# A change to a kernel

A Trainium2 kernel in raw Bass. Each change is traced through the code before it is run; then its result is given, and at the end why.

## The inputs

From the reference program:

~~~python
D_MODEL = 1024
BATCH = 1
SEQ = 256
DEPTH = 1
DEC_BATCH = 8
DEC_SEQ = 16
PAST_LEN = 512
CHUNK = 64
EPS = 1e-6
DN_HEADS = 4
DN_HEAD_DIM = 128
DN_WIDTH = DN_HEADS * DN_HEAD_DIM
DN_CONV = 4
SC_WIDTH = 256
SC_CONV = 3
MEM_LEN = 256
MEM_HEADS = 4
MEM_HEAD_DIM = 64
MEM_WIDTH = MEM_HEADS * MEM_HEAD_DIM
MIX_WIDTH = DN_WIDTH + SC_WIDTH + MEM_WIDTH
N_BRANCH = 3
IN_WIDTH = 4 * DN_WIDTH + 2 * DN_HEADS + 3 * SC_WIDTH + MEM_WIDTH + N_BRANCH * D_MODEL
N_EXPERTS = 32
TOP_K = 4
D_FF = D_MODEL
SWIGLU_ALPHA = 1.702
SWIGLU_LIMIT = 7.0
kernel_name = 'hybrid_deltanet_shortconv_mem_moe_stream_step'
~~~

The reference program's inputs, by name, type and shape:

~~~text
x_prompt: float32 [1, 256, 1024]
x_sample: float32 [8, 16, 1024]
mem_prompt: float32 [1, 256, 1024]
state_dn: float32 [1, 8, 4, 128, 128]
state_dn_conv: float32 [1, 8, 3, 1536]
state_sc_conv: float32 [1, 8, 2, 256]
cache_mem_k: float32 [1, 8, 256, 4, 64]
cache_mem_v: float32 [1, 8, 256, 4, 64]
w_in: float32 [1, 1024, 6152]
dn_conv_w: float32 [1, 4, 1536]
dn_A_log: float32 [1, 4]
dn_dt_bias: float32 [1, 4]
dn_norm_w: float32 [1, 128]
sc_conv_w: float32 [1, 3, 256]
mem_norm_w: float32 [1, 1024]
w_mem_kv: float32 [1, 1024, 512]
w_br: float32 [1, 1024, 1024]
w_o: float32 [1, 1024, 1024]
norm1_w: float32 [1, 1024]
norm2_w: float32 [1, 1024]
w_router: float32 [1, 1024, 32]
b_router: float32 [1, 32]
w_gate: float32 [1, 32, 1024, 1024]
b_gate: float32 [1, 32, 1024]
w_up: float32 [1, 32, 1024, 1024]
b_up: float32 [1, 32, 1024]
w_down: float32 [1, 32, 1024, 1024]
b_down: float32 [1, 32, 1024]
final_norm_w: float32 [1024]
~~~

## The kernel

This version passes the check below. Parts that the changes do not touch are left out, as marked.

~~~python
from contextlib import ExitStack
import concourse.bass as bass
import numpy as np
from concourse import mybir
P = 128
F32 = mybir.dt.float32
F32R = mybir.dt.float32r
BF16 = mybir.dt.bfloat16
I32 = mybir.dt.int32
ALU = mybir.AluOpType
ACT = mybir.ActivationFunctionType
AX = mybir.AxisListType
EPS = 1e-6
HEADS = 4
CAP = 64
LIMIT = 7.0
ALPHA = 1.702
LEVELS = (1, 2, 4, 8, 16, 32)
CONST_COLS = {}
_at = 0
for _name, _n in (
    ("ident", P), ("ones", P), ("upto_prompt", P), ("upto_sample", P), ("block_prompt", P), ("block_sample", P),
# ... lines 23 to 26 left out
CONST_WIDTH = _at
# ... lines 28 to 31 left out
    def put(name, value):
        a, n = CONST_COLS[name]
        table[:, a:a + n] = value
# ... lines 35 to 47 left out
def build(nc, A):
    D = A["x_prompt"].shape[2]
    KT8 = D // P
    E = A["w_router"].shape[2]
    TILES = 3
    TOK = TILES * P
    NSEQ = A["x_sample"].shape[0]
    LS = A["x_sample"].shape[1]
    MAX_OVER = TOK * 4 // CAP
    NQKV = 12
    LP = 3 + 256
    WP = LP + NSEQ * (3 + LS)
    SP2 = 2 + 256
    WS = SP2 + NSEQ * (2 + LS)
    TRUNK_PIECES = 17
    LAST_TRUNK = [max(n for n in range(TRUNK_PIECES) if n % 4 == s) for s in range(4)]
    ctx = ExitStack()
    with ctx:
        def sb(name, shape, dt=F32):
            return ctx.enter_context(nc.sbuf_tensor("sb_" + name, shape, dt))
        def sem(name):
            return ctx.enter_context(nc.semaphore("s_" + name))
# ... lines 70 to 74 left out
        def lay(name, shape, dt=F32, over=None, skip=0):
            words = int(np.prod(shape[1:]))
            words = (words + 7) // 8 * 8
            if over is None:
                at[name] = cursor[0]
                cursor[0] += words
                assert cursor[0] <= slab_words, (name, cursor[0])
            else:
                at[name] = at[over] + skip
            return nc.alloc_sbuf_tensor_at("sb_" + name, shape, dt, offset=slab_at + 4 * at[name])
        ring = lay("ring", [P, 6, 4096])
        h = lay("h", [P, TILES, D])
        r1 = lay("r1", [P, NQKV * WP])
        xn = lay("xn", [P, 3072])
        rq = lay("rq", [P, 4608])
        dg = lay("dg", [P, HEADS, TOK])
        sbb = lay("sbb", [P, 2, TOK])
        sp = lay("sp", [P, 2, WS])
        qm = lay("qm", [P, 2048])
        kvp = lay("kvp", [P, 2, 512])
        wk = lay("wk", [P, 2048])
        mq = lay("mq", [P, 2, TOK])
        st = lay("st", [P, HEADS, P])
        cw = lay("cw", [P, 12 * 28 + 2 * 19])
        co = lay("co", [P, 12 * 27 + 2 * 18])
# ... lines 100 to 102 left out
        norms = lay("norms", [P, 3 * KT8 + 1])
# ... lines 104 to 126 left out
        ps = ctx.enter_context(nc.psum_tensor("ps", [P, 8 * 512], F32))
        def bank(b, n=1):
            return ps[:, b * 512:(b + n) * 512]
        def const(name):
            a, n = CONST_COLS[name]
            return cst[:, a:a + n]
        ident = const("ident")
        ones = const("ones")
        def piece(slot):
            return ring[:, slot, :].rearrange("p (t n) -> p t n", t=KT8)
        rd = ring[:, 4:6, :].rearrange("p a n -> p (a n)")
# ... lines 138 to 145 left out
        qkv = rq[:, :].rearrange("p (c n) -> p c n", c=NQKV)
# ... lines 147 to 150 left out
        conv_acc = wk[:, 0:WP]
        cT = wk[:, 512:1280].rearrange("p (c n) -> p c n", c=2)
        hT = wk[:, 1280:2048].rearrange("p (c n) -> p c n", c=2)
        sq4 = r1[:, 0:1536].rearrange("p (c n) -> p c n", c=4)
        nr4 = r1[:, 1536:3072].rearrange("p (c n) -> p c n", c=4)
        cor = qm[0:27, 0:1536]
        kc = rd[:, 0:4096].rearrange("p (s m n) -> p s m n", s=NSEQ, m=2)
        vc = rd[:, 4096:8192].rearrange("p (s m n) -> p s m n", s=NSEQ, m=2)
        kT = r1[:, 0:4608].rearrange("p (b s m) -> p b s m", b=2, s=9)
        qmv = qm[:, :].rearrange("p (s b n) -> p s b n", s=NSEQ, b=2)
# ... lines 161 to 163 left out
        def t4(region, k):
            return region[:, k * 512:(k + 1) * 512].rearrange("p (h n) -> p h n", h=HEADS)
        gb, dTm, dec, eB, Am, Dm, Fm, Ym, Em = (t4(r1, k) for k in range(9))
        qkT, qd, bk, kd, bv, nwk, um, uT = (t4(rd, 8 + k) for k in range(8))
        oS, osq = t4(wk, 0), t4(wk, 1)
        umask = wk[:, 1024:2048].rearrange("p (s v) -> p s v", s=NSEQ)
        EARLY = 10
        FILL = (2, 2, 4)
        early_at = nc.alloc_sbuf_tensor_at("sb_early", [P, EARLY * TOK], F32, offset=slab_at + 4 * at["sp"])
        early = early_at[:, :].rearrange("p (k n) -> p k n", k=EARLY)
        assert at["sp"] + EARLY * TOK <= at["wk"]
        mg = rq[:, 0:3072].rearrange("p (t n) -> p t n", t=KT8)
        sig = wk[:, 0:1536].rearrange("p (a n) -> p a n", a=4)
        x2 = xn[:, :].rearrange("p (a n) -> p a n", a=3)
        x2T = r1[:, 0:3072].rearrange("p (t n) -> p t n", t=KT8)
        w2b = r1[:, 3072:4096]
# ... lines 180 to 191 left out
        def stream(kind, n):
            if isinstance(n, int) and n < E:
                return {"gate": max(12 * n - 4, 0), "up": 12 * n + 4, "down": 12 * n + (12 if n < E - 1 else 8)}[kind]
            return {"gate": 12 * n - 4, "up": 12 * n + 4, "down": 12 * n + 12}[kind]
        def stream_over(kind, n):
            return 12 * n + {"gate": 0, "up": 4, "down": 8}[kind]
        MATS = ("gate", "up", "down")
        names = """cst x_in mem_in rows_in vec_in wab_in kc_in vc_in st_in rout_in bdn_in
            ss rt5 rs5 xs xtr xT cwtr cwT wabstep pj pjev pads conv silu sc_in sc_done
            sq nsum nadd nsqrt norm co cotr cor kv_out corout
            ktr kT qm sc soft pexp pn ptr pT pv ym
            gates gcum gex gbr cumb dexp dmul kk kkev tok tokev lv Fready Yready Gready wkt nwk u uev utr uready oT oev osum onorm snew st_upd um yd st_all
            ab abx abl abg early earlyout
            gp gz gsig mrg wo hadd ss2 rt2 x2 x2tr x2T lgm lgx sel posm posx brt bT gtr gT bdm  overx
            P xg xhi xlo gev gT2 hg sgm uout uT2 hf hhi hlo yev pgt gsc pgtev acc accrd hi lo used
            fw_in fss frt fo fout out tabs""".split()
        S = {n: sem(n) for n in dict.fromkeys(names)}
# ... lines 209 to 230 left out
        def _(sp_):
            dma = sp_.dma_start
            def through(n):
                if n in (7, 8):
                    sp_.wait_ge(S["early"], 4 * (n - 6))
                elif n < 7:
                    sp_.wait_ge(S["pj"], 2 + 4 * n + (1 if n >= 4 else 0))
                elif n < 15:
                    sp_.wait_ge(S["gz"], 12 * ((n - 7) // 4) + min(4 * ((n - 7) % 4) + 4, 12))
                else:
                    sp_.wait_ge(S["wo"], 3 * (n - 14))
            def trunk_piece(n):
                if n >= 4:
                    through(n - 4)
                dma(piece(n % 4), trunk[n]).then_inc(loaded[n % 4], 16)
# ... lines 246 to 268 left out
            dma(kc, A["cache_mem_k"][0].rearrange("s (m p) h d -> p s m (h d)", p=P)).then_inc(S["kc_in"], 16)
            dma(vc, A["cache_mem_v"][0].rearrange("s (m p) h d -> p s m (h d)", p=P)).then_inc(S["vc_in"], 16)
            for n in range(5, 11):
                trunk_piece(n)
            sp_.wait_ge(S["cor"], 4)
            dma(outs[3][0, 0], cor[0:3, :]).then_inc(S["corout"], 16)
            dma(outs[8][0].rearrange("s r c -> (s r) c"), cor[3:27, :]).then_inc(S["corout"], 16)
            dma(outs[4][0, 0], scor[0:2, :]).then_inc(S["out"], 16)
            dma(outs[9][0].rearrange("s r c -> (s r) c"), scor[2:18, :]).then_inc(S["out"], 16)
            sp_.wait_ge(S["ktr"], 9)
            dma(states, A["state_dn"][0].rearrange("s h k v -> k s h v")).then_inc(S["st_in"], 16)
            trunk_piece(11)
            sp_.wait_ge(S["st_all"], 1)
            dma(outs[2][0, 0].rearrange("h k v -> k h v"), st[:, :, :]).then_inc(S["out"], 16)
            trunk_piece(12)
            sp_.wait_ge(S["st_all"], 2)
            dma(outs[7][0].rearrange("s h k v -> k s h v"), states).then_inc(S["out"], 16)
            for n in range(13, TRUNK_PIECES):
                trunk_piece(n)
            sp_.wait_ge(S["mrg"], EARLY)
            dma(wr, A["w_router"][0].rearrange("(p t) e -> p t e", t=KT8)).then_inc(S["rout_in"], 16)
            dma(br, A["b_router"].partition_broadcast(P).rearrange("p o e -> p (o e)")).then_inc(S["rout_in"], 16)
            sp_.wait_ge(S["mrg"], 24)
            dma(w2b, A["norm2_w"].partition_broadcast(P).rearrange("p o d -> p (o d)")).then_inc(S["rout_in"], 16)
            dma(bd, A["b_down"][0]).then_inc(S["bdn_in"], 16)
            for k, name in enumerate(("b_gate", "b_up")):
                dma(brow[:, k, :, :], A[name][0].rearrange("(r e) (f p) -> (e f) r p", r=2, p=P)).then_inc(S["bdn_in"], 16)
            weights = {"gate": wg, "up": wu, "down": wd}
            def matrix(kind, expert, free=None):
                for k in range(2):
                    if free is not None:
                        sp_.wait_ge(S["used"], free + 2 * k)
                    s = 2 * MATS.index(kind) + k
                    src = weights[kind][bass.ds(expert, 1), :, 4 * k:4 * k + 4, :]
                    dma(ring[:, s, :], src.rearrange("e p t n -> p (e t) n")).then_inc(loaded[s], 16)
# ... lines 304 to 338 left out
        LEVEL_STEPS = [sum(len(tile_levels[u]) - 1 for u in range(t)) for t in range(TILES + 1)]
        @block.tensor
        def _(pe):
            mm = nc.tensor.matmul
            def tr(out, in_, n=P):
                return nc.tensor.transpose(out, in_, ident[0:n, 0:n])
# ... lines 345 to 360 left out
            def step_start(q):
                if q >= 8:
                    pe.wait_ge(S["pjev"], q - 7)
# ... lines 364 to 388 left out
                    q += 1
            assert q == 27
            pe.wait_ge(S["pjev"], 27)
            for g in range(2):
                pe.wait_ge(S["sq"], g + 1)
                if g:
                    pe.wait_ge(S["nadd"], g)
                for c in range(4):
                    last = mm(bank(c)[:, 0:TOK], ones, sq4[:, c, :], start=True, stop=True)
                last.then_inc(S["nsum"], 1)
            pe.wait_ge(S["co"], 2)
            for c in range(12):
                last = tr(bank(4 + c // 4)[0:27, (c % 4) * P:(c % 4 + 1) * P], cov[:, c, :])
# ... lines 402 to 404 left out
                last = tr(bank(7)[0:18, c * P:(c + 1) * P], scov[:, c, :])
            last.then_inc(S["cotr"], 1)
            pe.wait_ge(S["kc_in"], 16)
            pe.wait_ge(S["nadd"], 2)
            pe.wait_ge(S["cor"], 4)
            for s in range(9):
                if s >= 8:
                    pe.wait_ge(S["kT"], s - 7)
                for b in range(2):
                    for m in range(2):
                        src = kc[:, s, m, b * P:(b + 1) * P] if s < 8 else kvp[:, m, b * P:(b + 1) * P]
                        last = tr(bank(s % 8)[:, (2 * b + m) * P:(2 * b + m + 1) * P], src)
                last.then_inc(S["ktr"], 1)
            pe.wait_ge(S["kT"], 9)
            pe.wait_ge(S["qm"], 1)
            pe.wait_ge(S["vc_in"], 16)
            for t in range(TILES):
                if t >= 1:
                    pe.wait_ge(S["ym"], t)
                for hh in range(4):
                    o = bank(2 * t + hh % 2)[:, (hh // 2) * 256:(hh // 2) * 256 + 256]
                    rows = slice(64 * (hh % 2), 64 * (hh % 2) + 64)
                    if t < 2:
                        last = mm(o, mq[rows, hh // 2, t * P:(t + 1) * P], kT[rows, hh // 2, 8, :], start=True, stop=True)
# ... lines 429 to 473 left out
            for t in range(TILES):
# ... lines 475 to 539 left out
                else:
# ... lines 541 to 548 left out
                    last.then_inc(S["u"], 1)
                    pe.wait_ge(S["utr"], 1)
                    for hh in range(HEADS):
                        last = tr(bank(2)[:, hh * P:(hh + 1) * P], uT[:, hh, :])
                    last.then_inc(S["u"], 1)
                    pe.wait_ge(S["uev"], 5)
                    for hh in range(HEADS):
                        o = bank(0)[:, hh * P:(hh + 1) * P]
                        for s in range(NSEQ):
                            c = slice(s * LS, (s + 1) * LS)
                            mm(o[:, c], states[:, s, hh, :], qd[:, hh, c], start=(s == 0), stop=False,
                               skip_group_check=True)
                        mm(o, um[:, hh, :], qkT[:, hh, :], start=False, stop=True, skip_group_check=True)
                    for hh in range(HEADS):
                        pe.wait_ge(S["um"], hh + 1)
                        if hh:
                            pe.wait_ge(S["st_upd"], 4 + hh)
                        for k in range(2):
                            last = mm(bank(6 + k), kd[:, hh, :], umask[:, 4 * k:4 * k + 4, :].rearrange("p s v -> p (s v)"),
                                      start=True, stop=True)
                        last.then_inc(S["snew"], 1)
                pe.wait_ge(S["oev"], t + 1)
                pe.wait_ge(S["earlyout"], filled[0] // KT8)
                last = mm(bank(1), ones, osq.rearrange("p h n -> p (h n)"), start=True, stop=True)
                last.then_inc(S["osum"], 1)
            pe.wait_ge(S["yd"], 3)
            k = 0
            branches = ((0, 4, dg), (4, 2, sbb), (6, 2, mq))
            for half in range(2):
                for b, (k0, kn, src) in enumerate(branches):
                    for c in range(4):
                        if k >= 4:
                            pe.wait_ge(S["mrg"], k - 3)
                        n = 7 + 4 * half + b
                        pe.wait_ge(loaded[n % 4], 16 * (n // 4 + 1))
                        w = piece(n % 4)
                        if k >= EARLY:
# ... lines 586 to 642 left out
            def gather(m, half, slots=2):
                pe.wait_ge(S["P"], m + 1)
                for t in range(4 * half, 4 * half + 4):
                    for a in range(TILES):
                        for k in range(3):
                            last = mm(bank(6, 2)[:, t * P:t * P + slots * CAP], split[:, k, a, t::KT8],
                                      onehot[:, a, 0:slots, 0:CAP],
                                      start=(a == 0 and k == 0), stop=(a == TILES - 1 and k == 2))
                last.then_inc(S["xg"], 1)
            def product(kind, q0, b, x):
                for j in range(halves):
                    pe.wait_ge(S["lo"], q0 + j + 1)
                    lo_part = w_lo[:, 2 * MATS.index(kind) + j // 2, 2048 * (j % 2):2048 * (j % 2) + 2048]
                    for i in range(2):
                        k = 2 * j + i
                        for c in range(2):
                            cols = slice(1024 * i + 512 * c, 1024 * i + 512 * c + 512)
                            mm(bank(b + c), x[:, k, :], w_hi[j][:, cols], start=(k == 0), stop=False)
                            last = mm(bank(b + c), x[:, k, :], lo_part[:, cols], start=False, stop=(k == 7))
                    last.then_inc(S["used"], 1)
            def turned(b, src, done):
                for f in range(8):
                    last = mm(bank(b)[:, f * CAP:(f + 1) * CAP], src[:, f * P:(f + 1) * P], const("fold"), start=True, stop=True)
                last.then_inc(done, 1)
            def gate_turned(n):
                pe.wait_ge(S["gev"], n + 1)
                turned(4, g_sb, S["gT2"])
            def up_turned(n):
                pe.wait_ge(S["uout"], n + 1)
                turned(5, u_sb, S["uT2"])
            def slots_turned(i, b, e):
                for a in range(TILES):
                    mm(bank(b)[:, a * P:(a + 1) * P], onehot[:, a, i, :], ident_b[:, :], start=True, stop=True)
                for a in range(TILES):
                    for k in range(3):
                        last = mm(bank(b)[:, TOK:TOK + 1], onehot[:, a, i, :], gate3[:, a, k, bass.ds(e, 1)],
                                  start=(a == 0 and k == 0), stop=(a == TILES - 1 and k == 2))
                last.then_inc(S["pgt"], 1)
            def scatter(m, a, items=2):
                for k in range(2):
                    pe.wait_ge(S["accrd"], 6 * m + 2 * a + k)
                    for i in range(items):
                        last = mm(bank(6 + k), pgT[:, i, a * P:(a + 1) * P], y_sb[:, i, 512 * k:512 * k + 512],
                                  start=(i == 0), stop=(i == items - 1))
                    last.then_inc(S["acc"], 1)
# ... lines 688 to 758 left out
        def _(act):
            f = nc.scalar.activation
            own = [0]
            def link(ins):
                own[0] += 1
                ins.then_inc(S["tabs"], 1)
                act.wait_ge(S["tabs"], own[0])
# ... lines 766 to 774 left out
            def xp_sample(c):
                return xp[:, c, LP:WP].rearrange("p (s k) -> p s k", k=3 + LS)[:, :, 3:3 + LS]
            act.wait_ge(S["cwtr"], 1)
            f(cw[:, :], bank(2)[:, 0:374], ACT.Copy).then_inc(S["cwT"], 1)
            def silu(c):
                act.wait_ge(S["conv"], c + 1)
                f(qkv[:, c, 0:256], conv_acc[:, 0:256], ACT.Silu)
                f(qkv[:, c, 256:TOK].rearrange("p (s k) -> p s k", k=LS),
                  conv_acc[:, LP:WP].rearrange("p (s k) -> p s k", k=3 + LS)[:, :, 0:LS], ACT.Silu).then_inc(S["silu"], 1)
# ... lines 784 to 803 left out
                last.then_inc(S["pjev"], 1)
                if 4 <= q < 4 + NQKV:
                    silu(q - 4)
            act.wait_ge(S["silu"], NQKV)
            act.wait_ge(S["co"], 1)
            for g in range(2):
                if g:
                    act.wait_ge(S["nsum"], g)
                f(sq4, qkv[:, 4 * g:4 * g + 4, :], ACT.Square).then_inc(S["sq"], 1)
                act.wait_ge(S["nadd"], g + 1)
                f(nr4, nr4, ACT.Sqrt).then_inc(S["nsqrt"], 1)
            for k in range(3):
                act.wait_ge(S["cotr"], k + 1)
                f(cor[:, 512 * k:512 * k + 512], bank(4 + k)[0:27, :], ACT.Copy).then_inc(S["cor"], 1)
# ... lines 818 to 823 left out
            act.wait_ge(S["ab"], 2)
            f(small[:, 128:140], small[:, 128:140], ACT.Ln).then_inc(S["abl"], 1)
            f(small[:, 144:156], small[:, 88:100], ACT.Sigmoid).then_inc(S["abg"], 1)
            act.wait_ge(S["norm"], 2)
            for s in range(9):
                act.wait_ge(S["ktr"], s + 1)
                f(kT[:, :, s, :], bank(s % 8).rearrange("p (b m) -> p b m", b=2), ACT.Copy).then_inc(S["kT"], 1)
            for t in range(TILES):
                act.wait_ge(S["soft"], t + 1)
                if t:
                    act.wait_ge(S["ptr"], t)
                for hh in range(4):
# ... lines 836 to 848 left out
            def keep(steps):
                for k in range(kept[0], min(steps // KT8, EARLY)):
                    act.wait_ge(S["early"], k + 1)
                    f(early[:, k, :], bank(3 - 2 * (k % 2))[:, 0:TOK], ACT.Copy).then_inc(S["earlyout"], 1)
                    kept[0] += 1
            steps = 0
            for t in range(TILES):
# ... lines 856 to 873 left out
                if t < 2:
                    for b in range(2):
                        act.wait_ge(S["u"], 2 * t + b + 1)
                        f(um[64 * b:64 * b + 64, :, :], bank(5)[64 * b:64 * b + 64, :].rearrange("p (h n) -> p h n", h=4),
                          ACT.Copy).then_inc(S["uev"], 1)
                    act.wait_ge(S["snew"], 2 * t + 2)
                else:
                    act.wait_ge(S["u"], 5)
                    f(uT, bank(5).rearrange("p (h n) -> p h n", h=4), ACT.Copy).then_inc(S["utr"], 1)
                    act.wait_ge(S["u"], 6)
                    f(um, bank(2).rearrange("p (h n) -> p h n", h=4), ACT.Copy).then_inc(S["uev"], 1)
                    act.wait_ge(S["snew"], 5)
                f(oS, bank(0).rearrange("p (h n) -> p h n", h=4), ACT.Copy)
                f(osq, bank(0).rearrange("p (h n) -> p h n", h=4), ACT.Square).then_inc(S["oev"], 1)
                act.wait_ge(S["onorm"], 2 * t + 1)
                f(osq, osq, ACT.Sqrt).then_inc(S["onorm"], 1)
            act.wait_ge(S["yd"], 3)
            for k in range(24):
                if k >= EARLY:
# ... lines 893 to 895 left out
                src = bank(2 * (k % 4))[:, 0:TOK] if k >= EARLY else early[:, k, :]
                f(sig[:, k % 4, :], src, ACT.Sigmoid).then_inc(S["gsig"], 1)
            act.wait_ge(S["hadd"], 6)
            for t in range(TILES):
# ... lines 900 to 913 left out
            def hi(kind, n, q0, j, free=True):
                s = 2 * MATS.index(kind) + j // 2
                act.wait_ge(loaded[s], 16 * len(range(s, TRUNK_PIECES, 4)) * (s < 4) + 16 + 16 * n)
                if free:
                    act.wait_ge(S["used"], q0 + j - 3)
                f(w_hi[j][:, :], ring[:, s, 2048 * (j % 2):2048 * (j % 2) + 2048], ACT.Copy).then_inc(S["hi"], 1)
            def x_hi(m, items=2):
                act.wait_ge(S["xg"], 2 * m + 2)
                f(xparts[:, 0:items, :, 0:CAP],
                  bank(6, 2).rearrange("p (t i c) -> p i t c", t=KT8, i=2)[:, 0:items], ACT.Copy).then_inc(S["xhi"], 1)
            def g_out(n, q0):
                act.wait_ge(S["used"], q0 + halves)
                f(g_sb[:, :], bank(0, 2), ACT.Copy).then_inc(S["gev"], 1)
            def u_out(n, q0):
                act.wait_ge(S["used"], q0 + halves)
                f(u_sb[:, :], bank(2, 2), ACT.Copy).then_inc(S["uout"], 1)
            def y_out(n, q0, i):
                act.wait_ge(S["used"], q0 + halves)
                f(y_sb[:, i, :], bank(2, 2), ACT.Copy).then_inc(S["yev"], 1)
            def slots_out(n, i, b):
                act.wait_ge(S["pgt"], n + 1)
                f(gs[:, i:i + 1], bank(b)[:, TOK:TOK + 1], ACT.Copy).then_inc(S["gsc"], 1)
                act.wait_ge(S["gsc"], n + 1)
                f(pgT[:, i, :], bank(b)[:, 0:TOK], ACT.Copy, scale=gs[:, i:i + 1]).then_inc(S["pgtev"], 1)
            def sigmoid(n):
                act.wait_ge(S["hg"], n + 1)
                f(sg, hg, ACT.Sigmoid, scale=ALPHA).then_inc(S["sgm"], 1)
            def h_hi(n):
                act.wait_ge(S["hf"], n + 1)
                f(hparts[:, :, 0:CAP], hu.rearrange("p (f c) -> p f c", f=8), ACT.Copy).then_inc(S["hhi"], 1)
# ... lines 944 to 1007 left out
        def _(dve):
            v = nc.vector
            own = [0]
            def link(ins):
                own[0] += 1
                ins.then_inc(vlink, 1)
                dve.wait_ge(vlink, own[0])
# ... lines 1015 to 1076 left out
            for c in range(2):
                last = v.tensor_copy(scov[:, c, 2:18].rearrange("p (s k) -> p s k", k=2),
                                     sp[:, c, SP2:WS].rearrange("p (s k) -> p s k", k=2 + LS)[:, :, LS:LS + 2])
            last.then_inc(S["co"], 1)
            for g in range(2):
                dve.wait_ge(S["nsum"], g + 1)
                if g:
                    dve.wait_ge(S["norm"], g)
                v.tensor_scalar(nr4, bank(0, 4).rearrange("p (c n) -> p c n", c=4)[:, :, 0:TOK], EPS, None,
                                ALU.add).then_inc(S["nadd"], 1)
                dve.wait_ge(S["nsqrt"], g + 1)
                link(v.reciprocal(nr4, nr4))
                v.scalar_tensor_tensor(out=qkv[:, 4 * g:4 * g + 4, :], in0=qkv[:, 4 * g:4 * g + 4, :],
                                       scalar=(float(P) ** -0.5 if g == 0 else 1.0), in1=nr4, op0=ALU.mult,
                                       op1=ALU.mult).then_inc(S["norm"], 1)
            lgt = small[:, 64:88].rearrange("p (a k) -> p a k", a=3)
            az = small[:, 192:204].rearrange("p (a k) -> p a k", a=3)
            link(v.tensor_tensor(az, lgt[:, :, 0:4], hb[:, 4:8].unsqueeze(1).to_broadcast([P, 3, 4]), ALU.add))
# ... lines 1095 to 1097 left out
            dve.wait_ge(S["abx"], 1)
            v.tensor_scalar(small[:, 128:140], small[:, 128:140], 1.0, None, ALU.add).then_inc(S["ab"], 1)
            dve.wait_ge(S["abl"], 1)
            link(v.scalar_tensor_tensor(out=small[:, 192:204], in0=small[:, 192:204], scalar=0.0, in1=small[:, 128:140],
# ... lines 1102 to 1104 left out
                                   in1=small[:, 108:112].unsqueeze(1).to_broadcast([P, 3, 4]), op0=ALU.mult, op1=ALU.mult)
            dve.wait_ge(S["abg"], 1)
            v.tensor_copy(gv[:, :, 4:8], small[:, 144:156].rearrange("p (a k) -> p a k", a=3)).then_inc(S["gates"], 1)
            dve.wait_ge(S["corout"], 32)
            link(v.memset(qm[:, :], 0.0))
            for s in range(NSEQ):
                last = v.tensor_copy(qmv[:, s, :, s * LS:(s + 1) * LS], mq[:, :, 256 + s * LS:256 + (s + 1) * LS])
            last.then_inc(S["qm"], 1)
            for t in range(TILES):
                dve.wait_ge(S["sc"], t + 1)
                link(v.tensor_reduce(small[:, 160:164], bank(2 * t, 2).rearrange("p (h m) -> p h m", h=4), AX.X, ALU.max))
                v.tensor_scalar(small[:, 160:164], small[:, 160:164], -0.125, None, ALU.mult).then_inc(S["soft"], 1)
                dve.wait_ge(S["pexp"], t + 1)
                link(v.reciprocal(small[:, 168:172], small[:, 164:168]))
                v.tensor_tensor(prob, prob, small[:, 168:172].unsqueeze(2).to_broadcast([P, 4, 256]), ALU.mult)\
                    .then_inc(S["pn"], 1)
            dve.wait_ge(S["gates"], 1)
            dve.wait_ge(S["ym"], 3)
            b3 = lambda x: x.unsqueeze(2).to_broadcast([P, HEADS, P])
            m3 = lambda x: x.unsqueeze(1).to_broadcast([P, HEADS, P])
            for t in range(TILES):
# ... lines 1126 to 1129 left out
                v.tensor_copy(gb, b3(g)).then_inc(S["gbr"], 1)
                dve.wait_ge(S["gcum"], t + 1)
                link(v.tensor_copy(small[:, 172:176], bank(0)[:, 0:4]))
                v.tensor_tensor(small[:, 176:180], bank(0)[:, 4:8], small[:, 172:176], ALU.subtract).then_inc(S["gex"], 1)
# ... lines 1134 to 1143 left out
                v.tensor_tensor(bv, bv4(5), b3(beta), ALU.mult).then_inc(S["tokev"], 1)
# ... lines 1145 to 1152 left out
                v.tensor_tensor(Dm, m3(ident), Em, ALU.subtract).then_inc(S["lv"], 1)
                dve.wait_ge(S["lv"], LEVEL_STEPS[t] + 2 * t + 1)
                v.tensor_tensor(Em, Am, m3(const("level2")), ALU.mult).then_inc(S["dmul"], 1)
                dve.wait_ge(S["Fready"], t + 1)
                v.tensor_copy(Fm, bv4(6)).then_inc(S["lv"], 1)
                for n in range(1, len(tile_levels[t])):
                    k = LEVEL_STEPS[t] + n
                    last_level = n == len(tile_levels[t]) - 1
                    dve.wait_ge(S["Gready"], k)
                    v.tensor_tensor(Fm, Fm, bv4(6), ALU.subtract)
                    if not last_level:
                        v.tensor_tensor(Em, Am, m3(const(f"level{tile_levels[t][n + 1]}")), ALU.mult)
                    v.tensor_tensor(Dm, Dm, bv4(2), ALU.subtract).then_inc(S["lv"], 1)
                if t < 2:
                    for b in range(2):
                        k = 2 * t + b
                        dve.wait_ge(S["snew"], k + 1)
                        if k == 0:
                            v.tensor_copy(st[:, :, :], bv4(6)).then_inc(S["st_upd"], 1)
                        else:
                            for hh in range(HEADS):
                                last = v.scalar_tensor_tensor(out=st[:, hh, :], in0=st[:, hh, :],
                                                              scalar=eB[:, hh, 64 * b + 63:64 * b + 64],
                                                              in1=bv4(6 + b)[:, hh, :], op0=ALU.mult, op1=ALU.add)
                            last.then_inc(S["st_upd"], 1)
                    if t == 1:
                        dve.wait_ge(S["st_upd"], 4)
                        v.tensor_copy(small[:, 210:211], st[:, 0, 0:1]).then_inc(S["st_all"], 1)
                else:
                    dve.wait_ge(S["uev"], 5)
                    for hh in range(HEADS):
                        if hh:
                            dve.wait_ge(S["snew"], 4 + hh)
                        v.tensor_tensor(umask, um[:, hh, :].unsqueeze(1).to_broadcast([P, NSEQ, P]),
                                        const("seq").unsqueeze(2).to_broadcast([P, NSEQ, P]), ALU.mult).then_inc(S["um"], 1)
                        dve.wait_ge(S["snew"], 5 + hh)
                        for s in range(NSEQ):
                            c = s * LS + LS - 1
                            last = v.scalar_tensor_tensor(out=states[:, s, hh, :], in0=states[:, s, hh, :],
                                                          scalar=eB[:, hh, c:c + 1],
                                                          in1=bank(6 + s // 4)[:, (s % 4) * P:(s % 4 + 1) * P],
                                                          op0=ALU.mult, op1=ALU.add)
                        last.then_inc(S["st_upd"], 1)
                    dve.wait_ge(S["st_upd"], 8)
                    v.tensor_copy(small[:, 210:211], states[:, 0, 0, 0:1]).then_inc(S["st_all"], 1)
                dve.wait_ge(S["osum"], t + 1)
                v.tensor_scalar(osq, bv4(1), 1.0 / P, EPS, ALU.mult, ALU.add).then_inc(S["onorm"], 1)
                dve.wait_ge(S["onorm"], 2 * t + 2)
                link(v.reciprocal(osq, osq))
                link(v.scalar_tensor_tensor(out=oS, in0=oS, scalar=norms[:, 24:25], in1=osq, op0=ALU.mult, op1=ALU.mult))
                v.tensor_tensor(dg[:, :, cols], dg[:, :, cols], oS, ALU.mult).then_inc(S["yd"], 1)
            for k in range(24):
                half, b, c = k // 12, k // 4 % 3, k % 4
                dst = mg[:, 4 * half + c, :]
# ... lines 1207 to 1303 left out
            def place(slots):
                items = slots.shape[2]
                v.tensor_tensor(onehot[:, :, 0:items, :],
                                const("slots2").unsqueeze(1).unsqueeze(1).to_broadcast([P, 3, items, 2 * CAP]),
                                slots.unsqueeze(3).to_broadcast([P, 3, items, 2 * CAP]), ALU.is_equal).then_inc(S["P"], 1)
            def lo(kind, q0, j):
                s = 2 * MATS.index(kind) + j // 2
                cols = slice(2048 * (j % 2), 2048 * (j % 2) + 2048)
                dve.wait_ge(S["hi"], q0 + j + 1)
                v.tensor_tensor(w_lo[:, s, cols], ring[:, s, cols], w_hi[j][:, :].bitcast(F32), ALU.subtract).then_inc(S["lo"], 1)
            def x_lo(m, items=2):
                dve.wait_ge(S["xhi"], m + 1)
                for i in range(items):
                    last = v.tensor_tensor(xparts[:, i, :, CAP:2 * CAP],
                                           bank(6, 2).rearrange("p (t i c) -> p i t c", t=KT8, i=2)[:, i],
                                           xparts[:, i, :, 0:CAP].bitcast(F32), ALU.subtract)
                last.then_inc(S["xlo"], 1)
            c8 = lambda x: x.rearrange("p (f c) -> p f c", f=8)
            biased = lambda b, e: b[:, bass.ds(e * 8, 8)].unsqueeze(2).to_broadcast([P, 8, CAP])
            def gate_in(n, e):
                dve.wait_ge(S["gT2"], n + 1)
                v.tensor_tensor(c8(hg), c8(bank(4)), biased(bg, e), ALU.add).then_inc(mlink, 1)
                dve.wait_ge(mlink, 4 * n + 1)
                v.tensor_scalar(hg, hg, LIMIT, None, ALU.min).then_inc(S["hg"], 1)
            def gate_mul(n):
                dve.wait_ge(S["sgm"], n + 1)
                v.tensor_tensor(hg, hg, sg, ALU.mult).then_inc(mlink, 1)
            def up_in(n, e):
                dve.wait_ge(S["uT2"], n + 1)
                v.tensor_tensor(c8(hu), c8(bank(5)), biased(bu, e), ALU.add).then_inc(mlink, 1)
                dve.wait_ge(mlink, 4 * n + 3)
                v.tensor_scalar(hu, hu, -LIMIT, LIMIT, ALU.max, ALU.min).then_inc(mlink, 1)
                dve.wait_ge(mlink, 4 * n + 4)
                v.scalar_tensor_tensor(out=hu, in0=hu, scalar=1.0, in1=hg, op0=ALU.add, op1=ALU.mult).then_inc(S["hf"], 1)
            def h_lo(n):
                dve.wait_ge(S["hhi"], n + 1)
                v.tensor_tensor(hparts[:, :, CAP:2 * CAP], c8(hu), hparts[:, :, 0:CAP].bitcast(F32),
                                ALU.subtract).then_inc(S["hlo"], 1)
            def add(m, a):
                for k in range(2):
                    dve.wait_ge(S["acc"], 6 * m + 2 * a + k + 1)
                    o = h[:, a, 512 * k:512 * k + 512]
                    v.tensor_tensor(o, o, bank(6 + k), ALU.add).then_inc(S["accrd"], 1)
# ... lines 1347 to 1445 left out
_INS = ['x_prompt', 'x_sample', 'mem_prompt', 'state_dn', 'state_dn_conv', 'state_sc_conv', 'cache_mem_k', 'cache_mem_v',
# ... lines 1447 to 1449 left out
_OUTS = [(1, 256, 1024), (8, 16, 1024), (1, 1, 4, 128, 128), (1, 1, 3, 1536), (1, 1, 2, 256), (1, 1, 256, 4, 64),
         (1, 1, 256, 4, 64), (1, 8, 4, 128, 128), (1, 8, 3, 1536), (1, 8, 2, 256)]
def kernel(**inputs):
# ... lines 1453 to 1456 left out
    for name in _INS:
        a = np.ascontiguousarray(inputs[name])
        arrays[f"in_{name}_dram"] = a
        aps[name] = nc.dram_tensor(f"in_{name}_dram", a.shape, mybir.dt.from_np(a.dtype), kind="ExternalInput").ap()
    arrays["in_consts_dram"] = constant_table()
    aps["consts"] = nc.dram_tensor("in_consts_dram", (P, CONST_WIDTH), F32, kind="ExternalInput").ap()
    for i, shape in enumerate(_OUTS):
        aps[f"out_{i}"] = nc.dram_tensor(f"out_{i}_dram", shape, F32, kind="ExternalOutput").ap()
# ... lines 1465 to 1468 left out
~~~

## The check

Each version is built for the chip and then run in the instruction-level simulator with its race detector on. The run must end, and the outputs must be finite and agree with the reference within bounds. A version can fail by a data race, a semaphore race, a deadlock, NaN or inf, wrong values, a read of memory that it has not written, or a refusal by the build. The simulator fills memory that was never written with NaN and refuses most reads of bytes that still belong to an earlier tile.

## Change 1, to the kernel above

~~~diff
--- before.py
+++ after.py
@@ -151,8 +151,8 @@
         conv_acc = wk[:, 0:WP]
         cT = wk[:, 512:1280].rearrange("p (c n) -> p c n", c=2)
         hT = wk[:, 1280:2048].rearrange("p (c n) -> p c n", c=2)
-        sq4 = r1[:, 0:1536].rearrange("p (c n) -> p c n", c=4)
-        nr4 = r1[:, 1536:3072].rearrange("p (c n) -> p c n", c=4)
+        sq4 = rd[:, 0:1536].rearrange("p (c n) -> p c n", c=4)
+        nr4 = rd[:, 1536:3072].rearrange("p (c n) -> p c n", c=4)
         cor = qm[0:27, 0:1536]
         kc = rd[:, 0:4096].rearrange("p (s m n) -> p s m n", s=NSEQ, m=2)
         vc = rd[:, 4096:8192].rearrange("p (s m n) -> p s m n", s=NSEQ, m=2)
@@ -166,7 +166,7 @@
         gb, dTm, dec, eB, Am, Dm, Fm, Ym, Em = (t4(r1, k) for k in range(9))
         qkT, qd, bk, kd, bv, nwk, um, uT = (t4(rd, 8 + k) for k in range(8))
         oS, osq = t4(wk, 0), t4(wk, 1)
-        umask = wk[:, 1024:2048].rearrange("p (s v) -> p s v", s=NSEQ)
+        umask = [x.rearrange("p (s v) -> p s v", s=NSEQ) for x in (wk[:, 1024:2048], r1[:, 2048:3072])]
         EARLY = 10
         FILL = (2, 2, 4)
         early_at = nc.alloc_sbuf_tensor_at("sb_early", [P, EARLY * TOK], F32, offset=slab_at + 4 * at["sp"])
@@ -200,7 +200,7 @@
             ss rt5 rs5 xs xtr xT cwtr cwT wabstep pj pjev pads conv silu sc_in sc_done
             sq nsum nadd nsqrt norm co cotr cor kv_out corout
             ktr kT qm sc soft pexp pn ptr pT pv ym
-            gates gcum gex gbr cumb dexp dmul kk kkev tok tokev lv Fready Yready Gready wkt nwk u uev utr uready oT oev osum onorm snew st_upd um yd st_all
+            gates gcum gex gbr cumb dexp dmul kk kkev tok tokev lv Fready Yready Gready wkt nwk u uev utr uready oready oT oev osum onorm snew st_upd um yd st_all
             ab abx abl abg early earlyout
             gp gz gsig mrg wo hadd ss2 rt2 x2 x2tr x2T lgm lgx sel posm posx brt bT gtr gT bdm  overx
             P xg xhi xlo gev gT2 hg sgm uout uT2 hf hhi hlo yev pgt gsc pgtev acc accrd hi lo used
@@ -275,7 +275,7 @@
             dma(outs[8][0].rearrange("s r c -> (s r) c"), cor[3:27, :]).then_inc(S["corout"], 16)
             dma(outs[4][0, 0], scor[0:2, :]).then_inc(S["out"], 16)
             dma(outs[9][0].rearrange("s r c -> (s r) c"), scor[2:18, :]).then_inc(S["out"], 16)
-            sp_.wait_ge(S["ktr"], 9)
+            sp_.wait_ge(S["norm"], 2)
             dma(states, A["state_dn"][0].rearrange("s h k v -> k s h v")).then_inc(S["st_in"], 16)
             trunk_piece(11)
             sp_.wait_ge(S["st_all"], 1)
@@ -283,7 +283,7 @@
             trunk_piece(12)
             sp_.wait_ge(S["st_all"], 2)
             dma(outs[7][0].rearrange("s h k v -> k s h v"), states).then_inc(S["out"], 16)
-            for n in range(13, TRUNK_PIECES):
+            for n in (14, 13, 15, 16):
                 trunk_piece(n)
             sp_.wait_ge(S["mrg"], EARLY)
             dma(wr, A["w_router"][0].rearrange("(p t) e -> p t e", t=KT8)).then_inc(S["rout_in"], 16)
@@ -389,13 +389,6 @@
                     q += 1
             assert q == 27
             pe.wait_ge(S["pjev"], 27)
-            for g in range(2):
-                pe.wait_ge(S["sq"], g + 1)
-                if g:
-                    pe.wait_ge(S["nadd"], g)
-                for c in range(4):
-                    last = mm(bank(c)[:, 0:TOK], ones, sq4[:, c, :], start=True, stop=True)
-                last.then_inc(S["nsum"], 1)
             pe.wait_ge(S["co"], 2)
             for c in range(12):
                 last = tr(bank(4 + c // 4)[0:27, (c % 4) * P:(c % 4 + 1) * P], cov[:, c, :])
@@ -405,7 +398,6 @@
                 last = tr(bank(7)[0:18, c * P:(c + 1) * P], scov[:, c, :])
             last.then_inc(S["cotr"], 1)
             pe.wait_ge(S["kc_in"], 16)
-            pe.wait_ge(S["nadd"], 2)
             pe.wait_ge(S["cor"], 4)
             for s in range(9):
                 if s >= 8:
@@ -415,13 +407,24 @@
                         src = kc[:, s, m, b * P:(b + 1) * P] if s < 8 else kvp[:, m, b * P:(b + 1) * P]
                         last = tr(bank(s % 8)[:, (2 * b + m) * P:(2 * b + m + 1) * P], src)
                 last.then_inc(S["ktr"], 1)
+            def norm_sums(g):
+                pe.wait_ge(S["sq"], g + 1)
+                if g:
+                    pe.wait_ge(S["nadd"], g)
+                for c in range(4):
+                    last = mm(bank(c)[:, 0:TOK], ones, sq4[:, c, :], start=True, stop=True)
+                last.then_inc(S["nsum"], 1)
             pe.wait_ge(S["kT"], 9)
-            pe.wait_ge(S["qm"], 1)
-            pe.wait_ge(S["vc_in"], 16)
             for t in range(TILES):
                 if t >= 1:
                     pe.wait_ge(S["ym"], t)
+                if t == 2:
+                    norm_sums(0)
+                    pe.wait_ge(S["qm"], 1)
+                    pe.wait_ge(S["vc_in"], 16)
                 for hh in range(4):
+                    if t == 2 and hh == 1:
+                        norm_sums(1)
                     o = bank(2 * t + hh % 2)[:, (hh // 2) * 256:(hh // 2) * 256 + 256]
                     rows = slice(64 * (hh % 2), 64 * (hh % 2) + 64)
                     if t < 2:
@@ -558,19 +561,25 @@
                             c = slice(s * LS, (s + 1) * LS)
                             mm(o[:, c], states[:, s, hh, :], qd[:, hh, c], start=(s == 0), stop=False,
                                skip_group_check=True)
-                        mm(o, um[:, hh, :], qkT[:, hh, :], start=False, stop=True, skip_group_check=True)
-                    for hh in range(HEADS):
-                        pe.wait_ge(S["um"], hh + 1)
-                        if hh:
-                            pe.wait_ge(S["st_upd"], 4 + hh)
-                        for k in range(2):
-                            last = mm(bank(6 + k), kd[:, hh, :], umask[:, 4 * k:4 * k + 4, :].rearrange("p s v -> p (s v)"),
-                                      start=True, stop=True)
-                        last.then_inc(S["snew"], 1)
+                        last = mm(o, um[:, hh, :], qkT[:, hh, :], start=False, stop=True, skip_group_check=True)
+                    last.then_inc(S["oready"], 1)
+                def state_product(hh):
+                    pe.wait_ge(S["um"], hh + 1)
+                    if hh >= 2:
+                        pe.wait_ge(S["st_upd"], 3 + hh)
+                    for k in range(2):
+                        last = mm(bank((6, 2)[hh % 2] + k), kd[:, hh, :],
+                                  umask[hh % 2][:, 4 * k:4 * k + 4, :].rearrange("p s v -> p (s v)"), start=True, stop=True)
+                    last.then_inc(S["snew"], 1)
+                if t == 2:
+                    state_product(0)
                 pe.wait_ge(S["oev"], t + 1)
                 pe.wait_ge(S["earlyout"], filled[0] // KT8)
                 last = mm(bank(1), ones, osq.rearrange("p h n -> p (h n)"), start=True, stop=True)
                 last.then_inc(S["osum"], 1)
+                if t == 2:
+                    for hh in range(1, HEADS):
+                        state_product(hh)
             pe.wait_ge(S["yd"], 3)
             k = 0
             branches = ((0, 4, dg), (4, 2, sbb), (6, 2, mq))
@@ -804,14 +813,6 @@
                 last.then_inc(S["pjev"], 1)
                 if 4 <= q < 4 + NQKV:
                     silu(q - 4)
-            act.wait_ge(S["silu"], NQKV)
-            act.wait_ge(S["co"], 1)
-            for g in range(2):
-                if g:
-                    act.wait_ge(S["nsum"], g)
-                f(sq4, qkv[:, 4 * g:4 * g + 4, :], ACT.Square).then_inc(S["sq"], 1)
-                act.wait_ge(S["nadd"], g + 1)
-                f(nr4, nr4, ACT.Sqrt).then_inc(S["nsqrt"], 1)
             for k in range(3):
                 act.wait_ge(S["cotr"], k + 1)
                 f(cor[:, 512 * k:512 * k + 512], bank(4 + k)[0:27, :], ACT.Copy).then_inc(S["cor"], 1)
@@ -824,11 +825,20 @@
             act.wait_ge(S["ab"], 2)
             f(small[:, 128:140], small[:, 128:140], ACT.Ln).then_inc(S["abl"], 1)
             f(small[:, 144:156], small[:, 88:100], ACT.Sigmoid).then_inc(S["abg"], 1)
-            act.wait_ge(S["norm"], 2)
+            act.wait_ge(S["co"], 1)
             for s in range(9):
                 act.wait_ge(S["ktr"], s + 1)
                 f(kT[:, :, s, :], bank(s % 8).rearrange("p (b m) -> p b m", b=2), ACT.Copy).then_inc(S["kT"], 1)
             for t in range(TILES):
+                if t == 2:
+                    act.wait_ge(S["silu"], NQKV)
+                    act.wait_ge(S["ktr"], 9)
+                    for g in range(2):
+                        if g:
+                            act.wait_ge(S["nsum"], g)
+                        f(sq4, qkv[:, 4 * g:4 * g + 4, :], ACT.Square).then_inc(S["sq"], 1)
+                        act.wait_ge(S["nadd"], g + 1)
+                        f(nr4, nr4, ACT.Sqrt).then_inc(S["nsqrt"], 1)
                 act.wait_ge(S["soft"], t + 1)
                 if t:
                     act.wait_ge(S["ptr"], t)
@@ -882,7 +892,7 @@
                     f(uT, bank(5).rearrange("p (h n) -> p h n", h=4), ACT.Copy).then_inc(S["utr"], 1)
                     act.wait_ge(S["u"], 6)
                     f(um, bank(2).rearrange("p (h n) -> p h n", h=4), ACT.Copy).then_inc(S["uev"], 1)
-                    act.wait_ge(S["snew"], 5)
+                    act.wait_ge(S["oready"], 1)
                 f(oS, bank(0).rearrange("p (h n) -> p h n", h=4), ACT.Copy)
                 f(osq, bank(0).rearrange("p (h n) -> p h n", h=4), ACT.Square).then_inc(S["oev"], 1)
                 act.wait_ge(S["onorm"], 2 * t + 1)
@@ -1078,17 +1088,6 @@
                 last = v.tensor_copy(scov[:, c, 2:18].rearrange("p (s k) -> p s k", k=2),
                                      sp[:, c, SP2:WS].rearrange("p (s k) -> p s k", k=2 + LS)[:, :, LS:LS + 2])
             last.then_inc(S["co"], 1)
-            for g in range(2):
-                dve.wait_ge(S["nsum"], g + 1)
-                if g:
-                    dve.wait_ge(S["norm"], g)
-                v.tensor_scalar(nr4, bank(0, 4).rearrange("p (c n) -> p c n", c=4)[:, :, 0:TOK], EPS, None,
-                                ALU.add).then_inc(S["nadd"], 1)
-                dve.wait_ge(S["nsqrt"], g + 1)
-                link(v.reciprocal(nr4, nr4))
-                v.scalar_tensor_tensor(out=qkv[:, 4 * g:4 * g + 4, :], in0=qkv[:, 4 * g:4 * g + 4, :],
-                                       scalar=(float(P) ** -0.5 if g == 0 else 1.0), in1=nr4, op0=ALU.mult,
-                                       op1=ALU.mult).then_inc(S["norm"], 1)
             lgt = small[:, 64:88].rearrange("p (a k) -> p a k", a=3)
             az = small[:, 192:204].rearrange("p (a k) -> p a k", a=3)
             link(v.tensor_tensor(az, lgt[:, :, 0:4], hb[:, 4:8].unsqueeze(1).to_broadcast([P, 3, 4]), ALU.add))
@@ -1105,12 +1104,25 @@
                                    in1=small[:, 108:112].unsqueeze(1).to_broadcast([P, 3, 4]), op0=ALU.mult, op1=ALU.mult)
             dve.wait_ge(S["abg"], 1)
             v.tensor_copy(gv[:, :, 4:8], small[:, 144:156].rearrange("p (a k) -> p a k", a=3)).then_inc(S["gates"], 1)
-            dve.wait_ge(S["corout"], 32)
-            link(v.memset(qm[:, :], 0.0))
-            for s in range(NSEQ):
-                last = v.tensor_copy(qmv[:, s, :, s * LS:(s + 1) * LS], mq[:, :, 256 + s * LS:256 + (s + 1) * LS])
-            last.then_inc(S["qm"], 1)
             for t in range(TILES):
+                if t == 1:
+                    dve.wait_ge(S["corout"], 32)
+                    link(v.memset(qm[:, :], 0.0))
+                    for s in range(NSEQ):
+                        last = v.tensor_copy(qmv[:, s, :, s * LS:(s + 1) * LS], mq[:, :, 256 + s * LS:256 + (s + 1) * LS])
+                    last.then_inc(S["qm"], 1)
+                if t == 2:
+                    for g in range(2):
+                        dve.wait_ge(S["nsum"], g + 1)
+                        if g:
+                            dve.wait_ge(S["norm"], g)
+                        v.tensor_scalar(nr4, bank(0, 4).rearrange("p (c n) -> p c n", c=4)[:, :, 0:TOK], EPS, None,
+                                        ALU.add).then_inc(S["nadd"], 1)
+                        dve.wait_ge(S["nsqrt"], g + 1)
+                        link(v.reciprocal(nr4, nr4))
+                        v.scalar_tensor_tensor(out=qkv[:, 4 * g:4 * g + 4, :], in0=qkv[:, 4 * g:4 * g + 4, :],
+                                               scalar=(float(P) ** -0.5 if g == 0 else 1.0), in1=nr4, op0=ALU.mult,
+                                               op1=ALU.mult).then_inc(S["norm"], 1)
                 dve.wait_ge(S["sc"], t + 1)
                 link(v.tensor_reduce(small[:, 160:164], bank(2 * t, 2).rearrange("p (h m) -> p h m", h=4), AX.X, ALU.max))
                 v.tensor_scalar(small[:, 160:164], small[:, 160:164], -0.125, None, ALU.mult).then_inc(S["soft"], 1)
@@ -1163,6 +1175,13 @@
                     if not last_level:
                         v.tensor_tensor(Em, Am, m3(const(f"level{tile_levels[t][n + 1]}")), ALU.mult)
                     v.tensor_tensor(Dm, Dm, bv4(2), ALU.subtract).then_inc(S["lv"], 1)
+                def output_norm():
+                    dve.wait_ge(S["osum"], t + 1)
+                    v.tensor_scalar(osq, bv4(1), 1.0 / P, EPS, ALU.mult, ALU.add).then_inc(S["onorm"], 1)
+                    dve.wait_ge(S["onorm"], 2 * t + 2)
+                    link(v.reciprocal(osq, osq))
+                    link(v.scalar_tensor_tensor(out=oS, in0=oS, scalar=norms[:, 24:25], in1=osq, op0=ALU.mult, op1=ALU.mult))
+                    v.tensor_tensor(dg[:, :, cols], dg[:, :, cols], oS, ALU.mult).then_inc(S["yd"], 1)
                 if t < 2:
                     for b in range(2):
                         k = 2 * t + b
@@ -1178,29 +1197,28 @@
                     if t == 1:
                         dve.wait_ge(S["st_upd"], 4)
                         v.tensor_copy(small[:, 210:211], st[:, 0, 0:1]).then_inc(S["st_all"], 1)
+                    output_norm()
                 else:
+                    def mask(hh):
+                        v.tensor_tensor(umask[hh % 2], um[:, hh, :].unsqueeze(1).to_broadcast([P, NSEQ, P]),
+                                        const("seq").unsqueeze(2).to_broadcast([P, NSEQ, P]), ALU.mult).then_inc(S["um"], 1)
                     dve.wait_ge(S["uev"], 5)
+                    mask(0)
+                    mask(1)
+                    output_norm()
                     for hh in range(HEADS):
-                        if hh:
-                            dve.wait_ge(S["snew"], 4 + hh)
-                        v.tensor_tensor(umask, um[:, hh, :].unsqueeze(1).to_broadcast([P, NSEQ, P]),
-                                        const("seq").unsqueeze(2).to_broadcast([P, NSEQ, P]), ALU.mult).then_inc(S["um"], 1)
                         dve.wait_ge(S["snew"], 5 + hh)
                         for s in range(NSEQ):
                             c = s * LS + LS - 1
                             last = v.scalar_tensor_tensor(out=states[:, s, hh, :], in0=states[:, s, hh, :],
                                                           scalar=eB[:, hh, c:c + 1],
-                                                          in1=bank(6 + s // 4)[:, (s % 4) * P:(s % 4 + 1) * P],
+                                                          in1=bank((6, 2)[hh % 2] + s // 4)[:, (s % 4) * P:(s % 4 + 1) * P],
                                                           op0=ALU.mult, op1=ALU.add)
                         last.then_inc(S["st_upd"], 1)
+                        if hh + 2 < HEADS:
+                            mask(hh + 2)
                     dve.wait_ge(S["st_upd"], 8)
                     v.tensor_copy(small[:, 210:211], states[:, 0, 0, 0:1]).then_inc(S["st_all"], 1)
-                dve.wait_ge(S["osum"], t + 1)
-                v.tensor_scalar(osq, bv4(1), 1.0 / P, EPS, ALU.mult, ALU.add).then_inc(S["onorm"], 1)
-                dve.wait_ge(S["onorm"], 2 * t + 2)
-                link(v.reciprocal(osq, osq))
-                link(v.scalar_tensor_tensor(out=oS, in0=oS, scalar=norms[:, 24:25], in1=osq, op0=ALU.mult, op1=ALU.mult))
-                v.tensor_tensor(dg[:, :, cols], dg[:, :, cols], oS, ALU.mult).then_inc(S["yd"], 1)
             for k in range(24):
                 half, b, c = k // 12, k // 4 % 3, k % 4
                 dst = mg[:, 4 * half + c, :]
~~~

### Trace

1. The diff, hunk by hunk.
 - `sq4`, `nr4`: from `r1[0:3072]` to `rd[0:3072]` (ring slot 4).
 - `umask` becomes two buffers, `wk[1024:2048]` and `r1[2048:3072]`.
 - Semaphore `oready`, already in the list of names, comes into use.
 - SP: the `states` load waits `norm` 2 instead of `ktr` 9; trunk order becomes 14, 13, 15, 16.
 - PE: the norm sums (banks 0-3) move into attention at t == 2; the waits on `nadd`, `qm` and `vc_in` move.
 - PE: state products alternate banks 6/7 and 2/3; product 0 precedes the `osum` matmul, products 1-3 follow it.
 - ACT: Square/Sqrt move to t == 2; the `norm` 2 wait before `kT` becomes `co` 1; `snew` 5 becomes `oready` 1.
 - DVE: the norm moves to t == 2 and the `qm` fill to t == 1; `output_norm()` runs before the state updates for t == 2.

2. `sq4`/`nr4` over `rd`. The bytes are the first 3072 words of `kc`. The last read of `kc` is the transposes ending in `ktr`, and ACT waits `ktr` 9 before the first Square. DVE writes `nr4` only after `nsum` 1, which follows `sq` 1. `vc` starts at word 4096 and is untouched. The `states` DMA waits `norm` 2; the last `nr4` read is the instruction that raises it, and the last `sq4` read (`nsum` 2) comes before it. Closed.

3. `kT` over `r1` without `norm` 2. The former Square into `r1` was guarded by `co` 1, and `kT` now has that same wait. The definition of `xp` and the first `co` increment are left out. `ktr` s+1 adds more: the printed PE order puts `co` 2 and `cor` 4 before the first `kc` transpose, so DVE has passed both carry copies. Closed on the printed lines.

4. Does the moved norm deadlock? PE at t = 2 waits `ym` 2, then `sq` 1. ACT at t == 2 gives Square (`sq` 1), then waits `nadd` 1. DVE at t == 2 waits `nsum` 1, which PE gives, then gives `nadd` 1; ACT gives `nsqrt` 1; DVE gives `norm` 1. PE waits `qm` 1, given by DVE at t == 1, and `vc_in`, issued before any of this. At hh == 1 PE waits `sq` 2 (after `sq` 1 ACT needed only `nadd` 1 and `nsum` 1) and `nadd` 1. `nsum` 2 lets DVE finish. No cycle. Scores of t = 2 use banks 4 and 5, so banks 0-3 do not meet them, and `ym` 2 retired the earlier tiles.

5. Who orders later readers of `qkv` after the norm? On DVE the `norm` 2 instruction precedes `pn` of t = 2 and `gbr`, and DVE is a strict FIFO. PE's delta-phase waits are partly left out, but the DVE products it waits on come after. Nothing printed goes against it.

6. SP. With `norm` 2 the queue stalls until late attention. Pieces 5 to 10 and `vc` were issued earlier, and `trunk_piece(11)` needs `early` 4 anyway. For 14 and 13, `through(10)` gives 12 * 0 + min(16, 12) = 12 and `through(9)` gives min(12, 12) = 12: the same threshold. They load slots 2 and 1 on separate `loaded` semaphores. Closed.

7. `umask[1]` over `r1[2048:3072]`, which is `Am` and `Dm`. `mask(1)` follows `uev` 5, which follows `u` 6. PE after `u` 6 reads `states`, `qd`, `um`, `qkT`, `kd` and `umask`, not `Dm`. DVE's own uses end with its last `lv`, which PE waited for before `u` 6, so `uev` 5 covers them. The next tenant, `x2T`, comes after the output projection. Closed.

8. Counts in the state products. `um` goes 1, 2 (masks 0, 1), then 3, 4. Product hh waits `um` hh+1. Product 2 waits `st_upd` 5 and product 3 waits 6; DVE starts this tile at 4 and raises 5 after hh 0 and 6 after hh 1, so the bank pairs are free. DVE waits `snew` 5 + hh, matching increments 5 to 8. Bank 3 also serves early fill, but PE waits `earlyout` before product 1. Bank 2 held the turned `uT`, read before `uev` 5. `oready` covers the last write of bank 0, which is what ACT reads. Closed inside the tile.

9. What did the old position of `output_norm` provide? Before the change, `yd` 3 was raised after `st_upd` 8, so it also meant that all state products and updates were done. Now DVE issues `mask(0)`, `mask(1)`, `output_norm()` (raising `yd` 3), and only then `wait snew 5`, eight updates, `mask(2)`, eight updates, `mask(3)`, and so on. Who waits on `yd` 3? ACT: `act.wait_ge(S["yd"], 3)`, then `for k in range(24)`. PE: `pe.wait_ge(S["yd"], 3)` before the branches, though behind its own state products.

10. ACT's writes after `yd` 3. `sig = wk[:, 0:1536]` in four parts of 384 words: k = 0 writes 0:384, k = 1 writes 384:768, k = 2 writes 768:1152, k = 3 writes 1152:1536. The source for k < 10 is `early[:, k, :]`, so the guard under `if k >= EARLY` does not apply. `umask[0]` is `wk[1024:2048]`. Thus k = 2 hits words 1024:1152 and k = 3 hits 1152:1536 of `umask[0]`.

11. Is `umask[0]` still live then? Product 0 is not the problem: PE issues it before the `osum` matmul, and `yd` 3 needs `osum`. But `mask(2)` is a DVE write of all of `wk[1024:2048]`, issued after `yd` 3 and after eight updates, and PE reads it in `state_product(2)`, ended by `snew` 7. Does ACT wait for `st_upd`, `um` 3 or `snew` 7 before k = 2? No such wait is printed between `yd` 3 and the Sigmoid. Lines 893 to 895 are left out; the first is the body of `if k >= EARLY`. A reuse wait on a merge count cannot bind before the fourth part is reused, at k = 4. So the ACT write of `sig` k = 2, 3 and the DVE write of `mask(2)` have no order between them, and neither do that ACT write and PE's read.

12. The consequence either way: if ACT goes first, `mask(2)` overwrites two sigmoids that DVE reads later in its k loop; if DVE goes first, ACT damages the mask under product 2. The Trainium skill's architecture page says the engines run in parallel and synchronize only through semaphores, so no hidden order exists.

13. A second place of the same kind: PE leaves its products 1-3 and meets `yd` 3 already satisfied. Product 3 has only been issued by then, and DVE may still be reading banks 6/7 for hh 2 and 2/3 for hh 3. The branch loop waits on `mrg` only from k = 4. Its matmul destinations are partly left out, so nothing is claimed beyond the possibility.

14. Forecast. The relocation of the norm, the new mask buffer and the counts close. The fault is that `yd` 3 no longer implies the end of the state updates, while ACT's `sig` writes over `umask[0]` rely on it. That overlap is unordered on every schedule and a race detector should report it; wrong values would be its later symptom. A data race is expected first.

Verdict before the run: it fails with a data race (chance of passing: 7 in 100).

### Result

The version failed with a data race.

~~~text
RaceCondition: Single-core race (core 0)
WRITE(sb_wk_59) without proper synchronization with prior op WRITE(sb_wk_59) which is DVE instruction #290, but this WRITE is only synchronized with DVE instructions through #281.
Prior Instruction I-4876 : DVE TensorTensor out=[dt.float32@sb_wk_59_set+1024:[[2048, 128], [1, 1024]]] in=[dt.float32@sb_ring_49_set+23808:[[24576, 128], [0, 8], [1, 128]], dt.float32@sb_cst_65_set+1664:[[1888, 128], [1, 8], [0, 128]]] op=AluOpType.mult  update:S[s_um]++1
Current Instruction I-3798 : ACT Activation out=[dt.float32@sb_wk_59_set+768:[[2048, 128], [1, 384]]] in=[dt.float32@sb_early_90_set+768:[[3840, 128], [1, 384]], 0, 1, 0] func=ActivationFunctionType.Sigmoid  update:S[s_gsig]++1
~~~

## Trying a fix

Steps 9 to 11 found this. DVE #290, mask(2), writes wk[1024:2048]; I-3798, ACT's sigmoid k = 2, writes wk[768:1152], synchronized with DVE only through #281. ACT needs snew 7 first. Step 13's PSUM reuse lost the same cover, so PE needs st_upd 8 before the branches.

~~~diff
--- before.py
+++ after.py
@@ -582,4 +582,5 @@
                         state_product(hh)
             pe.wait_ge(S["yd"], 3)
+            pe.wait_ge(S["st_upd"], 8)
             k = 0
             branches = ((0, 4, dg), (4, 2, sbb), (6, 2, mq))
@@ -904,4 +905,6 @@
                 if k >= 4:
                     act.wait_ge(S["mrg"], k - 3)
+                if k == 2:
+                    act.wait_ge(S["snew"], 7)
                 src = bank(2 * (k % 4))[:, 0:TOK] if k >= EARLY else early[:, k, :]
                 f(sig[:, k % 4, :], src, ACT.Sigmoid).then_inc(S["gsig"], 1)
~~~

snew 7 follows mask(2) through um 3 and ends PE's last read of umask[0]; k = 3 comes later in ACT's queue. st_upd reaches 4 + 4 = 8 after the last reads of banks 2, 3, 6 and 7. Neither count needs a later ACT sigmoid or branch matmul, so no cycle appears. The risk left is another reader or writer, in left-out lines, that relied on the old meaning of yd 3 or on the norm's old place. Chance of passing: 84 in 100.

The patched version passed the check.

The run confirms that `snew` 7 before k = 2 removes the reported race; the patched version was not run on a chip. The patch cures the fault. It gives up the overlap of ACT's sigmoids from k = 2 with `mask(2)` and product 2. The PE hunk was not tested alone and rests on left-out matmul destinations, so it is not proven. It also holds back k = 0, which may be more order than needed.

## Why change 1 failed

The rule, from the message and the Trainium skill's architecture page: engines run in parallel and only semaphores order them. Before the change `yd` 3 followed `dve.wait_ge(S["st_upd"], 8)`, so the one wait on `yd` 3 also told ACT and PE that every mask, product and update was done.

A chip could be harmed too: a mask or a sigmoid can be overwritten before its reader (not run).

The trace in hindsight. Two wordings slip: step 1 lists the `nadd` waits as moved, though `pe.wait_ge(S["nadd"], 2)` is dropped, and step 11 speaks of the fourth part at k = 4, where k % 4 gives the first. Steps 9 to 11 decided it, and they hold.

Step 11 rested partly on left-out lines, arguing that a reuse wait could not bind before k = 4; the message confirms that nothing ordered the pair. Steps 3, 5 and 13 also leaned on left-out lines.

The second doubt, step 13, is settled neither by the message nor by the run. The patched version closes it with `st_upd` 8, but no run had the ACT wait without that one. The printed `bank(2 * (k % 4))` serves ACT's sources from k = 10; if the branch products use the same pairs from the start, k = 1 likely takes banks 2/3 and k = 3 takes 6/7.

To carry over. When a semaphore increment is moved earlier on its engine, list everything that used to precede it, and for each waiter check the buffers and PSUM banks it reuses against the work that now follows the increment.
